# A change to a kernel

A Trainium2 kernel in raw Bass. Each change is traced through the code before it is run; then its result is given, and at the end why.

## The inputs

From the reference program:

~~~python
D_MODEL = 1024
BATCH = 1
SEQ = 512
DEPTH = 1
DEC_BATCH = 8
DEC_SEQ = 1
PAST_LEN = 4096
PAGE_SIZE = 128
N_META = 16
RWKV_WIDTH = D_MODEL // 2
RWKV_HEAD_DIM = 64
RWKV_HEADS = RWKV_WIDTH // RWKV_HEAD_DIM
DECAY_LORA = 64
AAA_LORA = 64
GATE_LORA = 128
SHIFT_WIDTH = 3 * RWKV_WIDTH + DECAY_LORA + AAA_LORA + GATE_LORA
LNX_EPS = 64e-5
RET_WIDTH = D_MODEL // 2
RET_HEADS = 4
RET_KEY_DIM = RET_WIDTH // RET_HEADS
RET_VAL_DIM = RET_WIDTH // RET_HEADS
RET_CHUNK = 128
ROPE_BASE = 10000.0
IN_WIDTH = SHIFT_WIDTH + 4 * RET_WIDTH + 2 * D_MODEL
N_GROUPS = 4
EXPERTS_PER_GROUP = 4
N_EXPERTS = N_GROUPS * EXPERTS_PER_GROUP
TOP_K = 2
EXPERT_FF = 256
RMS_EPS = 1e-6
kernel_name = "rwkv7_retention_hier_moe_step"
F32 = jnp.float32
_drawn_inputs = setup_inputs
def setup_inputs(seed: int = 0) -> dict:
    key = jax.random.key(seed)
    ks = jax.random.split(key, 40)
    n = lambda i, shape, s: jax.random.normal(ks[i], shape, F32) * s
    L = DEPTH
    return {
        'x_prompt': n(0, (BATCH, SEQ, D_MODEL), 1.0),
        'x_sample': n(1, (DEC_BATCH, DEC_SEQ, D_MODEL), 1.0),
        'state_wkv': n(2, (L, DEC_BATCH, RWKV_HEADS, RWKV_HEAD_DIM, RWKV_HEAD_DIM), 1.0),
        'state_shift': n(3, (L, DEC_BATCH, SHIFT_WIDTH), 1.0),
        'state_ret': n(4, (L, DEC_BATCH, RET_HEADS, RET_KEY_DIM, RET_VAL_DIM), 0.5),
        'meta_tokens': n(5, (N_META, D_MODEL), 1.0),
        'norm1_g': 1.0 + n(6, (L, D_MODEL), 0.05),
        'w_in': n(7, (L, D_MODEL, IN_WIDTH), D_MODEL ** -0.5),
        'shift_mu': jax.random.uniform(ks[8], (L, SHIFT_WIDTH), F32),
        'decay_w0': jax.random.uniform(ks[9], (L, RWKV_WIDTH), F32, -6.0, 1.0),
        'decay_up': n(10, (L, DECAY_LORA, RWKV_WIDTH), 0.1),
        'aaa_a0': n(11, (L, RWKV_WIDTH), 0.1),
        'aaa_up': n(12, (L, AAA_LORA, RWKV_WIDTH), 0.5 * AAA_LORA ** -0.5),
        'gate_up': n(13, (L, GATE_LORA, RWKV_WIDTH), GATE_LORA ** -0.5),
        'k_k': 0.85 + n(14, (L, RWKV_WIDTH), 0.05),
        'k_a': 1.0 + n(15, (L, RWKV_WIDTH), 0.05),
        'r_k': n(16, (L, RWKV_HEADS, RWKV_HEAD_DIM), 0.1),
        'lnx_w': 1.0 + n(17, (L, RWKV_WIDTH), 0.05),
        'lnx_b': n(18, (L, RWKV_WIDTH), 0.01),
        'w_branch_a': n(19, (L, RWKV_WIDTH, D_MODEL), RWKV_WIDTH ** -0.5),
        'w_branch_b': n(20, (L, RET_WIDTH, D_MODEL), RET_WIDTH ** -0.5),
        'w_out': n(21, (L, D_MODEL, D_MODEL), D_MODEL ** -0.5),
        'norm2_g': 1.0 + n(22, (L, D_MODEL), 0.05),
        'router_group_w': n(23, (L, D_MODEL, N_GROUPS), D_MODEL ** -0.5),
        'router_group_b': n(24, (L, N_GROUPS), 0.01),
        'router_expert_w': n(25, (L, D_MODEL, N_EXPERTS), D_MODEL ** -0.5),
        'router_expert_b': n(26, (L, N_EXPERTS), 0.01),
        'expert_w_gate': n(27, (L, N_EXPERTS, D_MODEL, EXPERT_FF), D_MODEL ** -0.5),
        'expert_w_up': n(28, (L, N_EXPERTS, D_MODEL, EXPERT_FF), D_MODEL ** -0.5),
        'expert_w_down': n(29, (L, N_EXPERTS, EXPERT_FF, D_MODEL), EXPERT_FF ** -0.5),
        'final_norm_g': 1.0 + n(30, (D_MODEL,), 0.05),
    }
def setup_inputs(seed=0):
    import zlib
    import numpy as np
    out = dict(_drawn_inputs(seed))
    spreads = {}
    factors = {'lnx_b': 5.41, 'router_group_b': 7.312, 'router_expert_b': 8.0}
    for name, (base, spread) in spreads.items():
        noise = np.random.default_rng([zlib.crc32(name.encode()), seed]).standard_normal(out[name].shape)
        drawn = base * np.exp(spread * noise) if base else spread * noise
        out[name] = jnp.asarray(drawn.astype(out[name].dtype))
    for name, factor in factors.items():
        out[name] = (out[name] * factor).astype(out[name].dtype)
    return out
~~~

## The kernel

This version passes the check below. Parts that the changes do not touch are left out, as marked.

~~~python
import math
from contextlib import ExitStack
import numpy as np
import concourse.bass as bass
from concourse import mybir
F32 = mybir.dt.float32
I32 = mybir.dt.int32
BF16 = mybir.dt.bfloat16
ALU = mybir.AluOpType
ACT = mybir.ActivationFunctionType
AX = mybir.AxisListType
P = 128
D = 1024
KD = D // P
META, SEQ, NB = 16, 512, 8
TP = META + SEQ
T = TP + NB
HT = T // 2
PAST = 4096
NP = 4
RH = 4
C = 64
CHUNKS = [(c * C, min(C, TP - c * C)) for c in range((TP + C - 1) // C)]
# ... lines 24 to 30 left out
TT = (T + P - 1) // P
LASTT = T - (TT - 1) * P
# ... lines 33 to 54 left out
CON = {}
_n = 0
for _name, _w in [("ident", P), ("bones", P), ("ones", P), ("tri", P), ("reset", TP), ("lev", len(LEVELS) * H),
                  ("lev0", 2 * H), ("eyeh", H), ("eye", C), ("ai", 2 * C), ("tie", 16),
# ... lines 59 to 61 left out
    CON[_name] = (_n, _w)
    _n += _w
NCON = _n
NKEEP = CON["smask"][0]
NFIRST = CON["ones"][0]
def constants():
    t = np.zeros((P, NCON), np.float32)
    def put(name, a):
        o, w = CON[name]
# ... lines 71 to 77 left out
    pos = np.concatenate([np.arange(TP), np.full(NB, PAST)]).astype(np.float32)
# ... lines 79 to 85 left out
    tok = np.arange(TT)[None, :] * P + p[:, None]
    put("dend", np.stack([np.where(tok < TP, np.exp(np.maximum(TP - 1 - tok, 0) * g), 0) for g in lg], 2))
    put("reset", np.broadcast_to(np.arange(TP) % C != 0, (P, TP)))
    row, col = p % 64, np.arange(C)
# ... lines 90 to 102 left out
    put("valid", tok < T)
# ... lines 104 to 121 left out
def order():
# ... lines 123 to 148 left out
    def prep(c, *what):
        return [(k, c, i) for k, i in what] if c < len(CHUNKS) else []
# ... lines 151 to 172 left out
    def parts(st, n):
        return [("pre", st, i) for i in range(n - 1)] + [st]
    for m in range(8):
        for st in proj(GB0 + m):
            fill += parts(st, PARTS["j_proj"])
        for hf in range(2):
            fill += parts(("j_bb", m, hf), PARTS["j_bb"])
    for m in range(8):
        for st in proj(GA0 + m):
            fill += parts(st, PARTS["j_proj"])
# ... lines 183 to 195 left out
        for _ in range(n):
# ... lines 197 to 209 left out
    def solved(c):
        if c < 0:
            return [], [], [], [], []
        w = CHUNKS[c][1]
# ... lines 214 to 220 left out
        n0, n1, _, _ = VAR[g]
# ... lines 222 to 228 left out
    for c in range(-1, len(CHUNKS) - 1):
        w = CHUNKS[c + 1][1]
        r, sa, y, sb, st = solved(c)
# ... lines 232 to 236 left out
        s += [("wk_a", c + 1)] + take(3, 1)
        s += [("wk_x", c + 1, 2)] + r + take(2, 1)
        s += [("wk_t", c + 1, 2), ("wk_k", c + 1)] + sa + ([("wk_sp", c)] if c >= 0 else [])
        s += ([("wk_e", c + 2)] if c + 2 < len(CHUNKS) else []) + take(2, 1)
        s += [("wk_x", c + 1, 4)] + y + take(1)
        s += [("wk_t", c + 1, 4)] + sb + prep(c + 2, ("wk_p", 0)) + take(2, 1)
        s += [("wk_x", c + 1, 8)] + st + prep(c + 2, ("wk_p", 1)) + take(2, 1)
# ... lines 244 to 249 left out
        if c == len(CHUNKS) - 2:
# ... lines 251 to 256 left out
    r, sa, _, _, st = solved(len(CHUNKS) - 1)
    s += r + take(2, 2) + sa + [("wk_sp", len(CHUNKS) - 1)] + take(2, 2) + st
# ... lines 259 to 277 left out
    for m in range(8):
        s += [("j_out", m, 0)] + ([("tok", 0, m - 1)] if m else [])
    s += [("j_out", 0, 1), ("tok", 0, 7), ("x2", 0)]
    for m in range(1, 8):
        s += [("j_out", m, 1)] + ([("ranked", 0)] if m == 2 else []) + ([("slotted", 0)] if m == 4 else [])
        if m >= 3:
            s += [("tok", 1, k) for k in (range(3) if m == 3 else [m - 1])]
    s += [("tok", 1, 7), ("tok4",), ("route",)]
# ... lines 286 to 304 left out
def hybrid_step(nc, I, O):
    with ExitStack() as ctx:
        E = ctx.enter_context
        sem_names = set()
        def sem(name):
            assert name not in sem_names
            sem_names.add(name)
            return E(nc.semaphore(name))
        NARENA = 51840
        arena = E(nc.sbuf_tensor("arena", [P, NARENA], F32))
        top = [0]
        def at(n, *dims, start=None):
            if start is None:
                start = top[0]
                top[0] += n
            assert start + n <= NARENA, (start, n)
            a = arena[:, start:start + n]
            if len(dims) == 2:
                return a.rearrange("p (a b) -> p a b", a=dims[0])
            if len(dims) == 3:
                return a.rearrange("p (a b c) -> p a b c", a=dims[0], b=dims[1])
            if len(dims) == 4:
                return a.rearrange("p (a b c d) -> p a b c d", a=dims[0], b=dims[1], c=dims[2])
            return a
        con = at(NKEEP)
        vec = at(NVEC)
        vec_end = top[0]
        up_wa = at(512)
        up_g = at(512)
        ab2 = at(NP * 2 * C, NP, 2, C, start=top[0] - 1024)
        kq2 = at(NP * 2 * C, NP, 2, C, start=top[0] - 512)
        u = at(KD * T, KD, T)
        u_end = top[0]
        wt = at(NW * 1024, NW, 8, P)
        ret_o = at(RH * T, RH, T)
        tmp = at(4 * T, 4, T)
        base = top[0]
        con1 = at(NCON - NKEEP)
        ret = at(16 * T, 16, T)
        kv = at(RH * 2 * TT * P, RH, 2, TT * P)
        k_smp = at(512, RH, P)
        sc = at(3 * (TP - RS[1]), 3, TP - RS[1])
        vb = at(512, 4, P)
        s_new = at(RH * 1024, RH, NB, P)
        o_smp = at(512, RH, P)
        o_diag = at(2 * P, 2, P)
        top1 = top[0]
        top[0] = base
        r_f = at(NP * T, NP, T)
        k_f = at(NP * T, NP, T)
        v_f = at(NP * T, NP, T)
        wad = at(T)
        gd = at(T)
        tok2 = at(3 * NP * C, 3, NP, C, start=top[0] - 2 * T)
        tp2 = at(2 * NP * H, 2, NP, H, start=top[0] - 2 * T + 3 * NP * C)
        b_f = at(NP * T, NP, T)
        kk_f = at(NP * T, NP, T)
        w_out = at(KD * KD * P, KD, KD, P, start=base)
        ly = at(NP * T, NP, T)
        g_f = at(NP * T, NP, T)
        bon = at(NP * T, NP, T)
        dif = bon[:, 3, :]
        raw0 = top[0]
        ep = at(2 * NP * (C + 1), 2, NP, C + 1)
        en = at(NP * C, NP, C)
        ar = at(2 * NP * 2 * C, 2, NP, 2, C)
        bk = at(2 * 2 * NP * C, 2, 2, NP, C)
        bkp = at(2 * NP * C, 2, NP, C)
        tp = [at(2 * NP * H, 2, NP, H), tp2]
        ab = [at(NP * 2 * C, NP, 2, C), ab2]
        kq = [at(NP * 2 * C, NP, 2, C), kq2]
        tok = [at(3 * NP * C, 3, NP, C), tok2]
        xl = at(NP * H, NP, H)
        y1 = at(NP * C, NP, C)
        rr = at(NP * C, NP, C)
        sa = at(NP * C, NP, C)
        st = at(2 * NP * C, 2, NP, C)
        stp = at(NP * C, NP, C)
        w_ba = [at(2048, KD // 2, NP, P, start=x) for x in (base - 4 * T - RH * T, raw0)]
        ws = at(2048, NP, NB, 64)
        smp0 = top[0]
        t1 = at(512, NB, 64)
        t2 = at(512, NB, 64)
        wsmp = at(NP * NB, NP, NB)
        top[0] = max(top[0], raw0 + 4096 + 6144)
        mg0 = top[0]
        merged = at(KD * T, KD, T)
        sga = at(KD * T, KD, T)
        raw = at(2 * (T + 1), 2, T + 1, start=mg0 + KD * T)
        rot = at(T, start=mg0 + KD * T)
        sh = at(SHIFT_TILES * 9, SHIFT_TILES, 9)
        eps = at(1)
        lnx_eps = at(1)
        dummy = at(1)
        shs = at(SHIFT_TILES * NB, SHIFT_TILES, NB, start=smp0)
# ... lines 400 to 404 left out
        def cc(name, *dims, rows=P):
            o, w = CON[name]
# ... lines 407 to 416 left out
        psum = E(nc.psum_tensor("psum", [P, 4096], F32))
        def bank(b, n=512, rows=P):
            return psum[0:rows, 512 * b:512 * b + n]
# ... lines 420 to 425 left out
        s_act = sem("s_act")
# ... lines 427 to 456 left out
        s_toks = sem("s_toks")
# ... lines 458 to 464 left out
        s_sa = sem("s_sa")
        s_py = sem("s_py")
        s_y1 = sem("s_y1")
        s_ps = sem("s_ps")
# ... lines 469 to 490 left out
        def cols(hf):
            return slice(hf * HT, (hf + 1) * HT)
        NCH = len(CHUNKS)
# ... lines 494 to 499 left out
        NLEV = [sum(1 for b in LEVELS[1:] if b < w) for _, w in CHUNKS]
        def tiles_of(c):
            w = CHUNKS[c][1]
            return [(p, s, d, slice(64 * s + H * d, 64 * s + H * d + min(w, H)), slice(H * d, H * d + min(w, H)))
                    for p in range(NP) for s in range(2) for d in range(2) if H * d < w]
        LEV0 = [sum(NLEV[:c]) for c in range(NCH)]
        def wk(c, s):
            t0, w = CHUNKS[c]
            return t0, w, slice(64 * s, 64 * s + 64), slice(64 * s, 64 * s + w)
# ... lines 509 to 520 left out
        top[0] = a1 + 6144
# ... lines 522 to 524 left out
        assert top[0] <= raw0 + 4096
# ... lines 526 to 531 left out
        top[0] = mg0 + 6144 + D
# ... lines 533 to 546 left out
        c_w, place, first, d_f, off, row = [at(2 * TT) for _ in range(6)]
# ... lines 548 to 550 left out
        assert top[0] <= mg0 + 2 * KD * T
        top[0] = u_gone
        g_row = at(D)
        ug0 = top[0]
        ue = at(2 * D, 2, KD, P)
        ug = at(2 * D, 2, D)
        assert top[0] <= base
        top[0] = ug0
# ... lines 559 to 572 left out
        assert top[0] <= base, top[0] - base
# ... lines 574 to 592 left out
        u2_dram = nc.dram_tensor("u2_rows", [T, D], F32, kind="Internal").ap()
# ... lines 594 to 610 left out
        d_u2 = sem("d_u2")
        d_x2w = sem("d_x2w")
        d_u2w = [sem(f"d_u2w{i}") for i in range(2)]
# ... lines 614 to 655 left out
        def u2_rows(t):
            return (yo if t // 2 == 1 else u2b)[0:rows_of(t), t % 2, :]
# ... lines 658 to 666 left out
        def ranked(dve, v, run, tt, i):
            t0, t1 = ((0, EARLY), (EARLY, TT))[i]
            rows = slice(t0 * (1 + NG), t1 * (1 + NG))
# ... lines 670 to 678 left out
            other = x.unsqueeze(2).broadcast_to(list(x.shape[:2]) + [4, 4])
            tt(gt[:, rows], other, me, ALU.is_gt)
            tt(eq[:, rows], other, me, ALU.is_equal)
# ... lines 682 to 691 left out
            j = slice(2 * t0, 2 * t1)
# ... lines 693 to 696 left out
        def placed(dve, v, run, tt, i):
            t0, t1 = ((0, EARLY), (EARLY, TT))[i]
            j = slice(2 * t0, 2 * t1)
# ... lines 700 to 703 left out
        def slotted(v, run, i):
            t0, t1 = ((0, EARLY), (EARLY, TT))[i]
            j = slice(2 * t0, 2 * t1)
# ... lines 707 to 753 left out
        def gather(pool, e):
            pool.indirect_dma_start(ug[:, e % 2, :], None, u2_dram, bass.IndirectOffsetOnAxis(ap=ids[:, e:e + 1], axis=0),
# ... lines 756 to 766 left out
        def _(sp):
# ... lines 768 to 774 left out
            def tables():
                for dst, src in ((con[:, NFIRST + P:NKEEP], I["con"][:, NFIRST + P:NKEEP]), (con1, I["con"][:, NKEEP:NCON]), (shs, I["sh0"]), (up_wa, I["up_wa"]),
                                 (up_g, I["up_g"])):
                    sp.dma_start(dst, src).then_inc(s_load2, 16)
# ... lines 779 to 819 left out
            sp.wait_ge(s_ps, 2 * NCH)
            sp.dma_start(w_ba[1], I["w_ba"][4:8].rearrange("m p k c -> p m k c")).then_inc(s_ba[1], 16)
            sp.dma_start(O["wkvp"], st[:, NCH % 2]).then_inc(s_out, 16)
# ... lines 823 to 827 left out
            for i in range(2):
                m = slice(4 * i, 4 * i + 4)
                sp.dma_start(w_out[:, m], I["w_out"][m].rearrange("m p k c -> p m k c")).then_inc(s_wo[i], 16)
                if i == 0:
# ... lines 832 to 834 left out
                    for dst, src in ((wr[:, :, 0:20], I["w_r"]), (bias, I["b_r"])):
                        sp.dma_start(dst, src).then_inc(d_ld, 16)
# ... lines 837 to 843 left out
                sp.dma_start(kv2[h], kv_dram[h, :, :, :]).then_inc(s_rets, 16)
                sp.dma_start(kvt2[h][0:LASTT], kvt_dram[h, :, :, :]).then_inc(s_rets, 16)
            def x2_out(t):
                sp.wait_ge(d_xc, t + 1)
                sp.dma_start(x2_dram[t * P:t * P + rows_of(t), :], x2t[0:rows_of(t), t, :]).then_inc(d_x2w, 16)
            def u2_out(t):
                sp.wait_ge(d_u2, t + 1)
                sp.dma_start(u2_dram[t * P:t * P + rows_of(t), :], u2_rows(t)).then_inc(d_u2w[t % 2], 16)
            for t in range(2):
                x2_out(t)
            for t in range(2):
                u2_out(t)
            job_done(sp, ("j_out", 3, 1))
            load_gu(sp, 2)
            job_done(sp, ("j_out", 5, 1))
            load_dn(sp, 2)
            sp.wait_ge(d_lt, 3)
            load_gu(sp, 3)
            for t in range(2, TT):
                u2_out(t)
            for t in range(2, TT):
                x2_out(t)
        @block.gpsimd
        def _(pool):
            pool.wait_ge(d_u2w[0], 16 * 3)
            pool.wait_ge(d_u2w[1], 16 * 2)
            first_rows(pool, at_first)
        @block.tensor
        def _(pe):
            mm = nc.tensor.matmul
            def open_job(step):
                b, n = SLOT[step]
                if n:
                    pe.wait_ge(s_free[b], n)
                return job_ps(step)
            def products(step, nk, rhs, part=None):
                kind, m, hf = step
                np_ = PARTS.get(kind)
                ps = job_ps(step) if part else open_job(step)
                i = WIDX[step]
                if hf == WTILES[i][2][0] and not part:
                    pe.wait_ge(s_w[i % NW], 16 * (i // NW + 1))
                for k in range(nk) if part is None else range(part * nk // np_, (part + 1) * nk // np_):
# ... lines 887 to 891 left out
                if part is None or part == np_ - 1:
# ... lines 893 to 903 left out
            for step in STEPS:
# ... lines 905 to 913 left out
                elif kind == "pre":
                    if step[1] == ("j_bb", 0, 0):
                        pe.wait_ge(s_on, RH)
                    _, whole_step, part = step
                    products(whole_step, *((KD, u) if whole_step[0] == "j_proj" else (NP, ret_o)), part)
                elif kind in ("j_vt", "j_kt", "j_t4"):
# ... lines 920 to 932 left out
                    else:
                        for t in range(TT - 1):
                            src = ret[:, (8 if kind == "j_vt" else 4) + h, t * P:(t + 1) * P]
                            last = nc.tensor.transpose(bank(bank_of(step))[:, t * P:(t + 1) * P], src, ident)
                    last.then_inc(s_job, 1)
                elif kind == "rs_a":
# ... lines 939 to 943 left out
                    for q in range(2):
                        r = slice(32 * q, 32 * q + LASTT)
# ... lines 946 to 984 left out
                elif kind == "j_lora":
# ... lines 986 to 988 left out
                    rows = {"w": slice(0, 64), "a": slice(64, P), "g": slice(0, P)}[k]
# ... lines 990 to 998 left out
                elif kind == "j_bb":
                    products(step, NP, ret_o, PARTS[kind] - 1)
                elif kind == "wk_a":
                    c = step[1]
                    t0, w, _, _ = wk(c, 0)
                    q = c % 2
                    pe.wait_ge(s_ab, c + 1)
                    if c:
                        pe.wait_ge(s_tri, 3 * c)
                        pe.wait_ge(s_tt, LEV0[c])
                        pe.wait_ge(s_st, c)
                        pe.wait_ge(s_toks, 3 * c)
                    if c >= 2:
                        pe.wait_ge(s_rr, c - 1)
                        pe.wait_ge(s_sa, 2 * c - 2)
                        pe.wait_ge(s_y1, c - 1)
                        pe.wait_ge(s_y, c - 1)
                    for i in range(2):
                        for p in range(NP):
                            for s in range(2):
                                _, _, full, part = wk(c, s)
                                o = psum[part, 1024 + 512 * i + 128 * p:1024 + 512 * i + 128 * p + 128]\
                                    .rearrange("p (a b) -> p a b", a=2)[:, :, 0:w]
                                mm(o, bk[full, q, i, p, 0:w], ar[full, q, p, :, 0:w], start=True, stop=True)
                    n = min(w, H)
                    for p, s, d, g, rd in tiles_of(c):
                        full = slice(64 * s, 64 * s + 64)
                        mm(psum[g, 2048 + H * p:2048 + H * p + n], ar[full, q, p, 0, rd], bk[full, q, 0, p, rd],
                           start=True, stop=True)
                    for p, s, d, g, rd in tiles_of(c):
                        full = slice(64 * s, 64 * s + 64)
                        last = mm(psum[g, 2176 + H * p:2176 + H * p + n], bk[full, q, 0, p, rd], ar[full, q, p, 0, rd],
                                  start=True, stop=True)
                    last.then_inc(s_pab, 1)
                    if c == 0:
                        pe.wait_ge(s_shift, SHIFT_TILES)
                    for i in range(2):
                        b = 7 - i
                        if i == 1:
                            pe.wait_ge(s_abp, 2 * c + 1)
                        for p in range(NP):
                            src = v_f[:, p, t0:t0 + w] if i == 0 else bkp[:, 0, p, 0:w]
                            last = nc.tensor.transpose(bank(b, 512, w)[:, p * P:(p + 1) * P], src, ident)
                        last.then_inc(s_px, 1)
                elif kind == "wk_k":
                    c = step[1]
                    _, w, _, _ = wk(c, 0)
                    pe.wait_ge(s_toks, 3 * c + 1)
# ... lines 1047 to 1050 left out
                elif kind == "wk_x":
# ... lines 1052 to 1057 left out
                    n = min(CHUNKS[c][1], H)
                    for p, s, d, g, rd in tiles_of(c):
                        last = mm(psum[g, 2304 + H * p:2304 + H * p + n], ab[c % 2][g, p, 0, rd], tp[c % 2][g, 0, p, 0:n],
                                  start=True, stop=True)
                    last.then_inc(s_pt, 1)
                elif kind == "wk_t":
# ... lines 1064 to 1066 left out
                    n = min(CHUNKS[c][1], H)
                    if 2 * b < n:
                        for p, s, d, g, rd in tiles_of(c):
                            mm(psum[g, 2560 + H * p:2560 + H * p + n], tp[c % 2][g, 1, p, 0:n], xl[g, p, 0:n],
                               start=True, stop=True)
                    for p, s, d, g, rd in tiles_of(c):
                        last = mm(psum[g, 2688 + H * p:2688 + H * p + n], xl[g, p, 0:n], tp[c % 2][g, 1, p, 0:n],
                                  start=True, stop=True)
                    last.then_inc(s_pr, 1)
                elif kind == "wk_r":
                    c = step[1]
                    q = c % 2
                    pe.wait_ge(s_st, c + 1)
                    pe.wait_ge(s_toks, 3 * c + (5 if c + 1 < NCH else 3))
                    pe.wait_ge(s_tri, 3 * c + 3)
                    if c:
                        pe.wait_ge(s_y, c)
                    for p in range(NP):
                        for s in range(2):
                            _, w, full, part = wk(c, s)
                            mm(psum[part, 3072 + 64 * p:3072 + 64 * p + 64], ar[full, q, p, 0, 0:w], st[full, q, p, :],
                               start=True, stop=False)
                        for s in range(2):
                            _, w, full, part = wk(c, s)
                            last = mm(psum[part, 3072 + 64 * p:3072 + 64 * p + 64], kq[q][part, p, 0, 0:w],
                                      tok[q][part, 0, p, :], start=False, stop=True)
                    last.then_inc(s_psa, 1)
                elif kind == "wk_sa":
                    c = step[1]
                    pe.wait_ge(s_tt, LEV0[c] + NLEV[c])
                    pe.wait_ge(s_rr, c + 1)
                    n = min(CHUNKS[c][1], H)
                    for p, s, d, g, rd in tiles_of(c):
                        if d == 0:
                            last = mm(psum[g, 3328 + 64 * p:3328 + 64 * p + 64], tp[c % 2][g, 1, p, 0:n], rr[g, p, :],
                                      start=True, stop=True)
                    last.then_inc(s_psa, 1)
                elif kind == "wk_y":
                    c = step[1]
                    pe.wait_ge(s_sa, 2 * c + 1)
                    pe.wait_ge(s_tri, 3 * c + 6)
                    for p, s, d, g, rd in tiles_of(c):
                        if d == 0:
                            last = mm(psum[64 * s + H:64 * s + 64, 1536 + 64 * p:1536 + 64 * p + 64], ab[c % 2][g, p, 0, H:C],
                                      sa[g, p, :], start=True, stop=True)
                    last.then_inc(s_py, 1)
                elif kind == "wk_sb":
                    c = step[1]
                    pe.wait_ge(s_y1, c + 1)
                    for p, s, d, g, rd in tiles_of(c):
                        if d == 1:
                            last = mm(psum[g, 3328 + 64 * p:3328 + 64 * p + 64], tp[c % 2][g, 1, p, :], y1[g, p, :],
                                      start=True, stop=True)
                    last.then_inc(s_psa, 1)
                elif kind == "wk_s":
                    c = step[1]
                    q = c % 2
                    pe.wait_ge(s_sa, 2 * c + (2 if CHUNKS[c][1] > H else 1))
                    if c + 1 < NCH:
                        pe.wait_ge(s_toks, 3 * c + 6)
                    for p in range(NP):
                        for s in range(2):
                            _, w, full, part = wk(c, s)
                            mm(psum[full, 3584 + 64 * p:3584 + 64 * p + 64], tok[q][part, 1, p, :], sa[part, p, :],
                               start=True, stop=False)
                        for s in range(2):
                            _, w, full, part = wk(c, s)
                            last = mm(psum[full, 3584 + 64 * p:3584 + 64 * p + 64], tok[q][part, 2, p, :],
                                      tok[q][part, 0, p, :], start=False, stop=True)
                    last.then_inc(s_ps, 1)
                    for p in range(NP):
                        for s in range(2):
                            _, w, full, part = wk(c, s)
                            mm(psum[full, 3072 + 64 * p:3072 + 64 * p + w], st[full, q, p, :], ar[full, q, p, 1, 0:w],
                               start=True, stop=False)
                        for s in range(2):
                            _, w, full, part = wk(c, s)
                            mm(psum[full, 3072 + 64 * p:3072 + 64 * p + w], sa[part, p, :], ab[q][part, p, 1, 0:w],
                               start=False, stop=False)
                        for s in range(2):
                            _, w, full, part = wk(c, s)
                            last = mm(psum[full, 3072 + 64 * p:3072 + 64 * p + w], tok[q][part, 0, p, :],
                                      kq[q][part, p, 1, 0:w], start=False, stop=True)
                    last.then_inc(s_ps, 1)
                elif kind in ("j_sk", "j_sv", "j_sy"):
                    p = step[1]
                    open_job(step)
                    pe.wait_ge(s_smt, 3 * p + {"j_sk": 1, "j_sv": 2, "j_sy": 3}[kind])
                    mm(job_ps(step, 512), bones, (t2 if kind == "j_sv" else t1), start=True, stop=True)\
                        .then_inc(s_job, 1)
                elif kind == "j_mean":
                    n = step[1]
                    open_job(step)
                    pe.wait_ge(s_y, -(-UNITS[n][3] // C) if UNITS[n][3] < T else NCH)
                    if UNITS[n][3] == T:
                        pe.wait_ge(s_ys, NP)
                    mm(un_ps(kind, n), bones, un(ly, n), start=True, stop=True).then_inc(s_job, 1)
                elif kind == "j_var":
                    g = step[1]
                    n0, n1, c0, c1 = VAR[g]
                    ps = open_job(step)
                    pe.wait_ge(s_vsd, n1)
# ... lines 1169 to 1200 left out
                elif kind == "tok":
# ... lines 1202 to 1207 left out
                    for q in range(2):
                        o = 1024 * (q + 1) + P * k
                        t = 2 * g + q
                        last = nc.tensor.transpose(psum[:, o:o + P], u[:, k, t * P:t * P + P], ident)
# ... lines 1212 to 1238 left out
                elif kind == "tok4":
                    for q in range(2):
                        job_read(pe, ("j_out", 6 + q, 1))
                    for k in range(KD):
                        last = nc.tensor.transpose(psum[0:LASTT, P * k:P * k + P], u[:, k, (TT - 1) * P:T], ident)
# ... lines 1244 to 1274 left out
        def _(act):
            own = [0]
            def run(ins, s=None):
                if s is None:
                    own[0] += 1
                    ins.then_inc(s_act, 1)
                    act.wait_ge(s_act, own[0])
                else:
                    ins.then_inc(s, 1)
            def f(out, in_, fn=ACT.Copy, s=None, **kw):
                run(nc.scalar.activation(out, in_, fn, **kw), s)
            act.wait_ge(s_set, 2)
            f(dummy, eps, ACT.Sqrt)
            for step in STEPS:
# ... lines 1289 to 1294 left out
                if kind == "j_norm":
# ... lines 1296 to 1298 left out
                    f(tmp[:, 0, cols(step[2])], job_ps(step), ACT.Sqrt, scale=1.0 / D, bias=eps, s=free)
                elif kind == "j_proj":
# ... lines 1301 to 1317 left out
                    elif m < GB0:
                        f(sga[:, m - GA0, cols(hf)], job_ps(step), ACT.Tanh, scale=0.5, s=free)
                    else:
                        f(merged[:, m - GB0, cols(hf)], job_ps(step), ACT.Tanh, scale=0.5, s=free)
# ... lines 1322 to 1325 left out
                elif kind == "j_t4":
                    h = step[1]
                    job_done(act, step)
                    for r in (slice(0, LASTT), slice(32, 32 + LASTT)):
# ... lines 1330 to 1341 left out
                elif kind == "j_orms":
                    _, h, hf = step
                    job_done(act, step)
                    f(tmp[:, h, cols(hf)], job_ps(step), ACT.Sqrt, scale=1.0 / P, bias=eps, s=free)
# ... lines 1346 to 1360 left out
                    f(tmp[:, step[1], cols(step[2])], job_ps(step), ACT.Sqrt, s=free)
                elif kind == "wk_e":
                    c = step[1]
                    t0, w, _, _ = wk(c, 0)
                    if c == 0:
                        act.wait_ge(s_bont, NP)
                        act.wait_ge(s_st, 1)
                    else:
                        act.wait_ge(s_ab, c)
                    if c >= 2:
                        act.wait_ge(s_sp, c - 1)
                    f(ep[:, c % 2, :, 1:w + 1], ly[:, :, t0:t0 + w], ACT.Exp, scale=-DECAY, s=s_e)
                    f(en[:, :, 0:w], ly[:, :, t0:t0 + w], ACT.Exp, scale=DECAY, s=s_e)
                    if c == 0:
                        f(wsmp, ly[:, :, TP:T], ACT.Exp, scale=-DECAY, s=s_sw)
                elif kind in ("wk_a", "wk_k"):
                    c = step[1]
                    if c >= 2 and kind == "wk_a":
                        act.wait_ge(s_ps, 2 * c - 2)
                    for i in (0, 1) if kind == "wk_a" else (2,):
                        act.wait_ge(s_px, 3 * c + i + 1)
                        for s in range(2):
                            _, w, full, part = wk(c, s)
                            src = bank(6 if i == 1 else 7, 512, w)\
                                .rearrange("t (p s k) -> t p s k", p=NP, s=2)[:, :, s, :]
                            nc.scalar.activation(tok[c % 2][part, i, :, :], src, ACT.Copy).then_inc(s_toks if s else s_act, 1)
                            if s == 0:
                                own[0] += 1
                        act.wait_ge(s_act, own[0])
                elif kind == "wk_r":
                    c = step[1]
                    act.wait_ge(s_psa, 3 * c + 1)
                    f(rr, bank(6, 256).rearrange("t (p k) -> t p k", p=NP), s=s_rr)
                elif kind in ("wk_sa", "wk_sb"):
                    c = step[1]
                    act.wait_ge(s_psa, 3 * c + (2 if kind == "wk_sa" else 3))
                    f(sa, psum[:, 3328:3584].rearrange("t (p k) -> t p k", p=NP), s=s_sa)
                elif kind == "wk_s":
                    c = step[1]
                    t0, w, _, _ = wk(c, 0)
                    act.wait_ge(s_ps, 2 * c + 2)
                    f(ly[:, :, t0:t0 + w], bank(6, 256).rearrange("t (p k) -> t p k", p=NP)[:, :, 0:w], s=s_y)
                elif kind == "j_mean":
                    job_read(act, step)
                    f(un(tmp, step[1]), un(ly, step[1]), ACT.Square, s=s_vsd)
                elif kind == "j_var":
                    job_done(act, step)
                    n0, _, c0, c1 = VAR[step[1]]
                    if step[1] == 2:
                        f(un(tmp, n0), job_ps(step, NP * (c1 - c0)).rearrange("t (p k) -> t p k", p=NP), ACT.Sqrt,
                          scale=1.0 / 64, bias=lnx_eps, s=free)
                    else:
                        f(tmp[:, 0, c0:c1], job_ps(step, c1 - c0), ACT.Sqrt, scale=1.0 / 64, bias=lnx_eps, s=free)
                elif kind == "x2":
                    act.wait_ge(s_out, 16 * (4 + 2 * RH))
                    act.wait_ge(d_x, 1)
# ... lines 1417 to 1421 left out
                    for t in range(2):
                        f(x2t[:, t, :], psum[:, 1024 * (t + 1):1024 * (t + 2)], s=d_xc)
# ... lines 1424 to 1427 left out
                    f(rstd[:, 0:2], ssq[:, 0:2], ACT.Sqrt, scale=1.0 / D, bias=eps2[:, :], s=d_rt)
                    act.wait_ge(d_rc, 1)
                    for t in range(2):
                        f(u2_rows(t), x2t[:, t, :], ACT.Copy, scale=rstd[:, t:t + 1], s=d_u2)
                elif kind == "tok" and step[1] == 1:
                    m = step[2]
                    if m == 0:
                        act.wait_ge(d_lt, 2)
                        f(logt[:, EARLY * P:HT], bank(7)[:, HT:T - EARLY * P])
                    job_read(act, ("j_out", m, 1))
                    f(merged[:, m, cols(0)], u[:, m, cols(1)], ACT.Square, s=d_ss)
                elif kind == "route":
                    act.wait_ge(d_lt, 3)
                    f(logt[:, cols(1)], bank(7, HT), s=d_ltc)
                    src = [psum[:, 1024:2048], psum[:, 2048:3072], psum[0:LASTT, 0:1024]]
                    act.wait_ge(d_lg, 2)
                    sums = bank(6)[:, LG0:LG0 + 32 * TT].rearrange("p (t c) -> p t c", c=32)[:, EARLY:TT, 20]
                    f(rstd[:, EARLY:TT], sums, ACT.Sqrt, scale=1.0 / D, bias=eps2[:, :], s=d_rt)
                    act.wait_ge(d_x, 3)
                    act.wait_ge(d_rc, 2)
                    act.wait_ge(d_u2w[0], 16)
                    for t in range(2, TT):
                        n = rows_of(t)
                        f(u2_rows(t), src[t - 2], ACT.Copy, scale=rstd[0:n, t:t + 1], s=d_u2)
                    for t in range(2, TT):
                        n = rows_of(t)
                        f(x2t[0:n, t, :], src[t - 2], s=d_xc)
                    act.wait_ge(d_ll, 1)
                    f(ex.rearrange("p t r e -> p (t r) e"), ll, ACT.Exp, s=d_ex)
                    job_done(act, ("j_rst", RH - 1))
                    f(ret_st, bank(7).rearrange("p (h v) -> p h v", v=P))
        @block.vector
        def _(dve):
            v = nc.vector
            own = [0]
            counts = {}
            def run(ins, s=None):
                s = s_dve if s is None else s
                counts[s.name] = counts.get(s.name, 0) + 1
                ins.then_inc(s, 1)
                if s.name in alone:
                    dve.wait_ge(s, counts[s.name])
            alone = {x.name for x in (s_dve, s_rc, s_sq, s_set, s_u, s_shift, s_kq, s_vb, s_sn, s_od, s_osq, s_ph, s_kkt,
# ... lines 1471 to 1483 left out
            for step in STEPS:
# ... lines 1485 to 1534 left out
                elif kind == "rs_v":
# ... lines 1536 to 1541 left out
                    for r in (slice(0, LASTT), slice(32, 32 + LASTT)):
                        tt(vb[r], kv[r, h, 1, (TT - 1) * P:TT * P].unsqueeze(1).broadcast_to([LASTT, 4, P]),
                           bc(cc("smask")[r], P), s=s_vb if r.start else None)
                elif kind == "rs_a":
                    h = step[1]
                    dve.wait_ge(s_rsp, h + 1)
                    stt(s_new[:, h].rearrange("p b v -> p (b v)"), s_new[:, h].rearrange("p b v -> p (b v)"),
                        GAMMA[h], psum[:, 3072:4096], ALU.mult, ALU.add, s=s_sn)
# ... lines 1550 to 1572 left out
                elif kind == "phase2":
# ... lines 1574 to 1577 left out
                    run(v.memset(psum[:, 3328:3584], 0.0))
                    run(v.memset(st[:, 0], 0.0), s_st)
# ... lines 1580 to 1589 left out
                elif kind == "scan":
# ... lines 1591 to 1593 left out
                    run(v.tensor_tensor_scan(ly[:, p, 0:TP], cc("reset"), ly[:, p, 0:TP], 0.0, ALU.mult, ALU.add))
# ... lines 1595 to 1613 left out
                elif kind == "wk_p":
                    _, c, i = step
                    q = c % 2
                    t0, w, _, _ = wk(c, 0)
                    x = slice(t0, t0 + w)
                    if i == 0:
                        dve.wait_ge(s_e, 2 * c + 2)
                    if i == 2 and c >= 2:
                        dve.wait_ge(s_ps, 2 * c - 2)
                    if i < 2:
                        tt(bk[:, q, i, :, 0:w], (b_f, k_f)[i][:, :, x], en[:, :, 0:w])
                    elif i == 2:
                        stt(ar[:, q, :, 0, 0:w], kk_f[:, :, x], -1.0, ep[:, q, :, 0:w], ALU.mult, ALU.mult)
                    else:
                        tt(ar[:, q, :, 1, 0:w], r_f[:, :, x], ep[:, q, :, 1:w + 1], s=s_ab)
                elif kind == "wk_d":
                    _, c, i = step
                    q = c % 2
                    _, w, _, _ = wk(c, 0)
                    if c and i == 0:
                        dve.wait_ge(s_px, 3 * c)
                    tt(bkp[:, i, :, 0:w], bk[:, q, i, :, 0:w], bc(ep[:, q, :, w], w), s=s_abp)
                elif kind == "wk_a":
                    c = step[1]
                    t0, w, _, _ = wk(c, 0)
                    dve.wait_ge(s_pab, c + 1)
                    if c >= 2:
                        dve.wait_ge(s_ps, 2 * c - 2)
                    tpc = tp[c % 2]
                    b2 = bank(2).rearrange("t (p a k) -> t p a k", p=NP, a=2)
                    ai = pairs(cc("ai", 2, C)[:, :, 0:w])
# ... lines 1645 to 1649 left out
                    tt(ab[c % 2][:, :, :, 0:w], b2[:, :, :, 0:w], ai, s=s_tri)
                elif kind == "wk_x":
                    _, c, b = step
                    l = LEVELS.index(b)
                    _, w, _, _ = wk(c, 0)
                    dve.wait_ge(s_pt, LEV0[c] + l)
                    n = min(w, H)
                    tt(xl[:, :, 0:n], psum[:, 2304:2432].rearrange("t (p k) -> t p k", p=NP)[:, :, 0:n],
                       pairs(cc("lev", 5, H)[:, l, 0:n]), s=s_xl)
                    if b == 2:
                        tt(kq[c % 2][:, :, :, 0:w], bank(3).rearrange("t (p a k) -> t p a k", p=NP, a=2)[:, :, :, 0:w],
                           pairs(cc("ai", 2, C)[:, :, 0:w]), s=s_tri)
                elif kind == "wk_t":
                    _, c, b = step
                    l = LEVELS.index(b)
                    _, w, _, _ = wk(c, 0)
# ... lines 1666 to 1670 left out
                elif kind == "wk_y":
# ... lines 1672 to 1674 left out
                    tt(y1, psum[:, 1536:1792].rearrange("t (p k) -> t p k", p=NP), rr, ALU.add, s=s_y1)
                elif kind == "wk_sp":
                    c = step[1]
                    q = c % 2
                    tt(stp, st[:, q], bc(ep[:, q, :, CHUNKS[c][1]], C), s=s_sp)
                elif kind == "wk_s":
                    c = step[1]
                    q = c % 2
                    dve.wait_ge(s_ps, 2 * c + 1)
                    tt(st[:, 1 - q], bank(7, 256).rearrange("t (p k) -> t p k", p=NP), stp, ALU.add, s=s_st)
# ... lines 1685 to 1818 left out
        def blocks(e):
            x = [(P * e + BLOCK * c) // CAP for c in range(P // BLOCK)]
            if x[0] == x[1] and x[2] == x[3]:
                return [(slice(64 * c, 64 * c + 64), x[2 * c]) for c in range(2)]
            return [(slice(BLOCK * c, BLOCK * c + BLOCK), x[c]) for c in range(P // BLOCK)]
# ... lines 1824 to 1834 left out
        with nc.Fori(0, rounds) as r:
# ... lines 1836 to 1838 left out
            with nc.Block(no_gpsimd_drain=True) as block:
# ... lines 1840 to 1911 left out
                def _(pe):
                    mm = nc.tensor.matmul
                    def to_channels(e):
# ... lines 1915 to 1917 left out
                        for k in range(KD):
                            last = nc.tensor.transpose(psum[:, P * k:P * (k + 1)], ug[:, e % 2, P * k:P * (k + 1)], ident)
# ... lines 1920 to 1923 left out
                    def gate_up(i):
# ... lines 1925 to 1931 left out
                        for k in range(KD):
                            for part, x in blocks(i):
                                last = mm(bank(2 + i % 2)[part], ue[:, i % 2, k, part], w_gu[x % NWE][:, k, :],
# ... lines 1935 to 1943 left out
                    def down(e):
# ... lines 1945 to 1951 left out
                        if e == NPASS - 1:
                            at_least(pe, z_add[0], 1, 1)
                            for q in range(2):
                                for f in range(2):
                                    for part, x in blocks(e):
                                        last = mm(bank(down_bank(e) + q)[part], hht(e)[:, f, part],
# ... lines 1958 to 1960 left out
                        for f in range(2):
                            for q in range(2):
                                for part, x in blocks(e):
                                    last = mm(bank(down_bank(e) + q)[part], hht(e)[:, f, part],
# ... lines 1965 to 1989 left out
                def _(act):
# ... lines 1991 to 1996 left out
                    def hidden_out(e):
# ... lines 1998 to 2000 left out
                        a(hht(e).rearrange("p f t -> p (f t)"), bank(4, 256), ACT.Copy).then_inc(q_hte, 1)
                    def rows_out(e):
# ... lines 2003 to 2008 left out
                        a(yo[:, e % 2, :], psum[:, o:o + 1024], ACT.Copy, scale=w_s[:, e:e + 1]).then_inc(q_yo, 1)
                    squares = [0]
                    def square(t):
# ... lines 2012 to 2019 left out
                        a(junk[0:n], x, ACT.Square, scale=D ** -0.5, accum_out=fs[0:n, t:t + 1]).then_inc(z_ss, 1)
# ... lines 2021 to 2057 left out
                    a(junk[:, 0:512], x[:, 0:512], ACT.Square, scale=D ** -0.5,
                      accum_out=fs[:, TT + LATE:TT + LATE + 1]).then_inc(z_hs, 1)
                    at_least(act, z_add[LATE - 1], 1, 1)
                    a(junk[:, 512:1024], x[:, 512:1024], ACT.Square, scale=D ** -0.5,
# ... lines 2062 to 2067 left out
                def _(dve):
# ... lines 2069 to 2071 left out
                    def rows_in(e):
                        at_least(dve, q_tr, NPASS, e + 1)
                        tt(ue[:, e % 2], psum[:, 0:1024].rearrange("p (k t) -> p k t", k=KD),
# ... lines 2075 to 2102 left out
                    def summed(j):
# ... lines 2104 to 2106 left out
                        v.scalar_tensor_tensor(late[:, j, :], psum[:, o:o + 1024], w_s[:, e:e + 1], late[:, j, :], ALU.mult,
# ... lines 2108 to 2226 left out
~~~

## The check

Each version is built for the chip and then run in the instruction-level simulator with its race detector on. The run must end, and the outputs must be finite and agree with the reference within bounds. A version can fail by a data race, a semaphore race, a deadlock, NaN or inf, wrong values, a read of memory that it has not written, or a refusal by the build. The simulator fills memory that was never written with NaN and refuses most reads of bytes that still belong to an earlier tile.

## Change 1, to the kernel above

~~~diff
--- before.py
+++ after.py
@@ -355,7 +355,8 @@
         v_f = at(NP * T, NP, T)
         wad = at(T)
         gd = at(T)
-        tok2 = at(3 * NP * C, 3, NP, C, start=top[0] - 2 * T)
+        tokv2 = at(NP * C, NP, C, start=top[0] - 2 * T)
+        tk2 = at(2 * NP * C, 2, NP, C, start=top[0] - 2 * T + NP * C)
         tp2 = at(2 * NP * H, 2, NP, H, start=top[0] - 2 * T + 3 * NP * C)
         b_f = at(NP * T, NP, T)
         kk_f = at(NP * T, NP, T)
@@ -373,11 +374,12 @@
         tp = [at(2 * NP * H, 2, NP, H), tp2]
         ab = [at(NP * 2 * C, NP, 2, C), ab2]
         kq = [at(NP * 2 * C, NP, 2, C), kq2]
-        tok = [at(3 * NP * C, 3, NP, C), tok2]
+        tokv = [at(NP * C, NP, C), tokv2]
+        tk = [at(2 * NP * C, 2, NP, C), tk2]
+        sv = [at(2 * NP * C, 2, NP, C, start=x) for x in (None, CON["reset"][0])]
         xl = at(NP * H, NP, H)
         y1 = at(NP * C, NP, C)
         rr = at(NP * C, NP, C)
-        sa = at(NP * C, NP, C)
         st = at(2 * NP * C, 2, NP, C)
         stp = at(NP * C, NP, C)
         w_ba = [at(2048, KD // 2, NP, P, start=x) for x in (base - 4 * T - RH * T, raw0)]
@@ -1015,11 +1017,13 @@
                         pe.wait_ge(s_y, c - 1)
                     for i in range(2):
                         for p in range(NP):
-                            for s in range(2):
-                                _, _, full, part = wk(c, s)
-                                o = psum[part, 1024 + 512 * i + 128 * p:1024 + 512 * i + 128 * p + 128]\
-                                    .rearrange("p (a b) -> p a b", a=2)[:, :, 0:w]
-                                mm(o, bk[full, q, i, p, 0:w], ar[full, q, p, :, 0:w], start=True, stop=True)
+                            for a in range(2):
+                                for s in range(2):
+                                    full = wk(c, s)[2]
+                                    b, part = (i, wk(c, s)[3]) if a == 0 else (s, wk(c, s ^ i)[3])
+                                    o = 1024 + 512 * b + 128 * p + 64 * a
+                                    mm(psum[part, o:o + w], bk[full, q, i, p, 0:w], ar[full, q, p, a, 0:w],
+                                       start=True, stop=True)
                     n = min(w, H)
                     for p, s, d, g, rd in tiles_of(c):
                         full = slice(64 * s, 64 * s + 64)
@@ -1089,7 +1093,7 @@
                         for s in range(2):
                             _, w, full, part = wk(c, s)
                             last = mm(psum[part, 3072 + 64 * p:3072 + 64 * p + 64], kq[q][part, p, 0, 0:w],
-                                      tok[q][part, 0, p, :], start=False, stop=True)
+                                      tokv[q][part, p, :], start=False, stop=True)
                     last.then_inc(s_psa, 1)
                 elif kind == "wk_sa":
                     c = step[1]
@@ -1108,7 +1112,7 @@
                     for p, s, d, g, rd in tiles_of(c):
                         if d == 0:
                             last = mm(psum[64 * s + H:64 * s + 64, 1536 + 64 * p:1536 + 64 * p + 64], ab[c % 2][g, p, 0, H:C],
-                                      sa[g, p, :], start=True, stop=True)
+                                      sv[c % 2][g, s, p, :], start=True, stop=True)
                     last.then_inc(s_py, 1)
                 elif kind == "wk_sb":
                     c = step[1]
@@ -1126,27 +1130,19 @@
                         pe.wait_ge(s_toks, 3 * c + 6)
                     for p in range(NP):
                         for s in range(2):
-                            _, w, full, part = wk(c, s)
-                            mm(psum[full, 3584 + 64 * p:3584 + 64 * p + 64], tok[q][part, 1, p, :], sa[part, p, :],
-                               start=True, stop=False)
+                            full = wk(c, s)[2]
+                            last = mm(psum[full, 3584 + 64 * p:3584 + 64 * p + 64], tk[q][:, s, p, :], sv[q][:, s, p, :],
+                                      start=True, stop=True)
+                    last.then_inc(s_ps, 1)
+                    w = CHUNKS[c][1]
+                    for p in range(NP):
+                        o = slice(3072 + 64 * p, 3072 + 64 * p + w)
                         for s in range(2):
-                            _, w, full, part = wk(c, s)
-                            last = mm(psum[full, 3584 + 64 * p:3584 + 64 * p + 64], tok[q][part, 2, p, :],
-                                      tok[q][part, 0, p, :], start=False, stop=True)
-                    last.then_inc(s_ps, 1)
-                    for p in range(NP):
+                            full = wk(c, s)[2]
+                            mm(psum[full, o], st[full, q, p, :], ar[full, q, p, 1, 0:w], start=True, stop=False)
                         for s in range(2):
-                            _, w, full, part = wk(c, s)
-                            mm(psum[full, 3072 + 64 * p:3072 + 64 * p + w], st[full, q, p, :], ar[full, q, p, 1, 0:w],
-                               start=True, stop=False)
-                        for s in range(2):
-                            _, w, full, part = wk(c, s)
-                            mm(psum[full, 3072 + 64 * p:3072 + 64 * p + w], sa[part, p, :], ab[q][part, p, 1, 0:w],
-                               start=False, stop=False)
-                        for s in range(2):
-                            _, w, full, part = wk(c, s)
-                            last = mm(psum[full, 3072 + 64 * p:3072 + 64 * p + w], tok[q][part, 0, p, :],
-                                      kq[q][part, p, 1, 0:w], start=False, stop=True)
+                            full = wk(c, s)[2]
+                            last = mm(psum[full, o], sv[q][:, s, p, :], (ab, kq)[s][q][:, p, 1, 0:w], start=False, stop=True)
                     last.then_inc(s_ps, 1)
                 elif kind in ("j_sk", "j_sv", "j_sy"):
                     p = step[1]
@@ -1377,13 +1373,20 @@
                     c = step[1]
                     if c >= 2 and kind == "wk_a":
                         act.wait_ge(s_ps, 2 * c - 2)
+                    q = c % 2
+                    if kind == "wk_a" and CHUNKS[c][1] < C:
+                        f(tk[q], tk[q], ACT.Copy, scale=0.0)
                     for i in (0, 1) if kind == "wk_a" else (2,):
                         act.wait_ge(s_px, 3 * c + i + 1)
+                        w = CHUNKS[c][1]
+                        src = bank(6 if i == 1 else 7, 512, w).rearrange("t (p s k) -> t p s k", p=NP, s=2)
                         for s in range(2):
-                            _, w, full, part = wk(c, s)
-                            src = bank(6 if i == 1 else 7, 512, w)\
-                                .rearrange("t (p s k) -> t p s k", p=NP, s=2)[:, :, s, :]
-                            nc.scalar.activation(tok[c % 2][part, i, :, :], src, ACT.Copy).then_inc(s_toks if s else s_act, 1)
+                            part, other = wk(c, s)[3], wk(c, 1 - s)[3]
+                            if i == 0:
+                                nc.scalar.activation(sv[q][other, s, :, :], src[:, :, s, :], ACT.Copy).then_inc(s_act, 1)
+                                own[0] += 1
+                            dst = (tokv[q][part, :, :], tk[q][part, s, :, :], tk[q][other, s, :, :])[i]
+                            nc.scalar.activation(dst, src[:, :, s, :], ACT.Copy).then_inc(s_toks if s else s_act, 1)
                             if s == 0:
                                 own[0] += 1
                         act.wait_ge(s_act, own[0])
@@ -1394,7 +1397,10 @@
                 elif kind in ("wk_sa", "wk_sb"):
                     c = step[1]
                     act.wait_ge(s_psa, 3 * c + (2 if kind == "wk_sa" else 3))
-                    f(sa, psum[:, 3328:3584].rearrange("t (p k) -> t p k", p=NP), s=s_sa)
+                    for s in range(2):
+                        full = wk(c, s)[2]
+                        f(sv[c % 2][full, s, :, :], psum[full, 3328:3584].rearrange("t (p k) -> t p k", p=NP),
+                          s=s_sa if s else None)
                 elif kind == "wk_s":
                     c = step[1]
                     t0, w, _, _ = wk(c, 0)
~~~

### Trace

**Step 1, hunks in order.**
- Allocation: `tok2` becomes `tokv2` and `tk2`; `tok` becomes `tokv` and `tk`. `sv` is new, with slot 1 at arena offset `CON["reset"][0]`, and `sa` is gone.
- PE `wk_a`: the first products are split per `a`, with new bank and partition choices in banks 2 and 3.
- PE `wk_r`, `wk_y`: operands renamed to `tokv` and `sv`.
- PE `wk_s`: the state product and the y product contract over 128 partitions, from `tk`, `sv`, `ab`, `kq`.
- ACT `wk_a`/`wk_k`: extra copies into `sv`, new destinations, and a zeroing of `tk` on a short chunk.
- ACT `wk_sa`/`wk_sb`: one copy becomes two, with `s_act` then `s_sa`.

**Step 2, space.** `tokv2` takes 256 words and `tk2` 512, which is the old 768, so `tp2` still starts where `tk2` ends. In the raw area, with H = 32, the sum to `wsmp` was 10152 words. It is now 10152 + 512 - 256 = 10408. The line `max(top[0], raw0 + 4096 + 6144)` gave 10240, so `mg0` moves by 168 words, or 672 bytes. The arena limit is 51840 words. `NVEC`, `NW` and some constants are left out, so the total cannot be formed. The printed later layouts are bounded by `mg0`, `base` or `raw0` and move with them. A small risk remains.

**Step 3, sv[1] over the reset table.** Constant offsets are 0, 128, 256, 384, then `reset` at 512 with width 528. The slot needs 2*4*64 = 512 words, so it fits inside the table. Could a reader still need it? The printed reader is `tensor_tensor_scan(ly..., cc("reset"), ...)`. `wk_e` for c = 0 consumes the scanned `ly`, and `s_e`, `s_ab` and `s_px` carry the order forward to ACT's `wk_a` of c = 1, its first writer. No printed line reads `reset` later.

**Step 4, wk_a placement.** For a = 0, `b = i` and part is head s, as before. For a = 1:
- i=0, s=0 goes to bank 2, rows of half 0.
- i=0, s=1 goes to bank 3, half 1.
- i=1, s=0 goes to bank 2, half 1.
- i=1, s=1 goes to bank 3, half 0.

So `ab[:, p, 1]` holds head 0's b-product in half 0 and its k-product in half 1. `kq[:, p, 1]` holds head 1's b-product in half 1 and its k-product in half 0. Both are masked by the same `pairs(cc("ai", ...))`, so the masks still suit. Every bank 2 and 3 write precedes `s_pab`, which DVE awaits.

**Step 5, sv and tk against those operands.** v of head s goes to `sv[other, s]` and sa to `sv[full, s]`. The b-transpose (i=1) goes to `tk[part, s]` and the k-transpose (i=2) to `tk[other, s]`. The state product is b·sa plus k·v over 128 rows, equal to the removed pair. The y product takes `ab` for s=0 and `kq` for s=1, and the halves agree with step 4. Nothing is swapped.

**Step 6, the short chunk.** Chunk 8 has w = 16 and q = 0. Rows 16–63 and 80–127 of `sv[0]` v-halves hold chunk 6 values, which are finite. `tk[0]` is zeroed by `f(tk[q], tk[q], ACT.Copy, scale=0.0)` before its new rows arrive, so stale rows meet zeros. For y, DVE writes all 128 partitions of `ab` and `kq`; rows past 15 against columns 0–15 lie below the causal mask and become zero. The stale PSUM under the mask is finite. `sa` rows past 15 come from columns cleared by `v.memset(psum[:, 3328:3584], 0.0)` or earlier chunks. No NaN route appears.

**Step 7, overwrites.** ACT at c >= 2 waits `s_ps` 2c - 2, after both product groups of chunk c - 2; at c = 8 this is 14. That covers old readers of `sv`, `tk` and `tokv`. The zeroing also reads chunk 6's `tk`, whose `s_toks` writes PE awaited (3*6 + 6 = 24) before those products, so the chain orders it. `f` without s then waits on `s_act`.

**Step 8, counts.** For i = 0, `s_act` gains three (both `sv` copies and the s=0 `tokv`) and `own` gains three; `s_toks` gains one. For i = 1 and 2 the counts are one and one. `wk_sa` adds one to `s_act`, waited, and one to `s_sa`, so 2c + 1 and 2c + 2 hold. PE's `s_sa` wait in `wk_s` lies behind ACT's `s_act` waits, so the v-halves and the s=0 half of `tk` have landed. `wk_r` awaits `s_toks` 3c + 5, or 27 at c = 8, both beyond ACT's wait for i = 0. `wk_sb` rewrites `sv` only after `s_psa` 3c + 3, behind `wk_y` through `s_py` and `s_y1`.

**Step 9, accumulation.** In y, `start=True` on quadrants 0–1 and on 2–3, then the 128-row product adds to each. Different halves are different zero regions, and p = 1 opens only after p = 0 is closed. The state product is one matmul with start and stop. `s_ps` still rises twice.

**Step 10, row tiles.** Does the new placement put two row tiles into one bank and quadrant? For i = 1, each p issues: row 0 to bank 3 half 0; row 64 to bank 3 half 1; row 0 to bank 2 half 1; row 64 to bank 3 half 0. The next p begins with row 0 to bank 3 half 0. The last two neighbours are different 64-row tiles writing the same bank and quadrants with no wait. The Trainium skill's PSUM page says such TensorE writes may collide and software must keep them apart. In the old loop head s always went from row half s to partition half s. This is a genuine exposure on silicon. The addresses are disjoint and both writes sit on one queue, where the TensorE page gives program-order start and completion. An address-based race detector would see no overlap; whether the check models row-tile collisions is not shown.

**Step 11, legality.** ACT copies start at partitions 0 or 64, read PSUM, write SBUF. Matmul operands share start partition 0 in the new 128-row products of `wk_s`, and outputs start at 0 or 64. PE never writes SBUF. Shapes w×4×64 agree on both sides.

**Step 12, weighing.** Values, counts and buffer reuse close. Two risks stay open: the row-tile meeting in bank 3, first met at chunk 0, and the arena growth of 168 words. The riskiest new access that closes is the chunk 8 full-height read of `tk` and `sv`, closed by the `scale=0.0` line. The forecast is a pass, with a PSUM conflict as the chief alternative.

Verdict before the run: it passes the check (chance of passing: 60 in 100).

### Result

The version failed with a data race.

~~~text
PsumBankConflict: PSUM bank conflict (core 0): PE WRITE(psum) and the earlier PE WRITE(psum) both use PSUM bank 2, partitions 64-95, and nothing orders them: the earlier instruction is PE instruction #694 and engine PE is only synchronized with PE instructions through #668. PSUM collision: two Tensor Engine matmuls from different row tiles (stationary operands at SBUF partitions 64 and 0, tiling mode 64x64) write the same PSUM bank quadrant (partitions 64-127 and 64-127) without ordering. The PE array runs different row tiles of one tiling mode concurrently; on trn2 this is NRT error 1004 (PSUM_COLLISION) at 4 or more fp32 columns per matmul and silently wrong sums at 1-2 columns.
Prior Instruction I-1418 :  PE Matmult out=[dt.float32@psum_set+263552:[[4096, 64], [1, 64]]] in=[dt.float32@arena_set+3351565:[[51840, 64], [1, 64]], dt.float32@arena_set+3352397:[[51840, 64], [1, 64]]] start_tensor_calc=True stop_tensor_calc=True tile_size=(64, 64) tile_position=(64, 64) 
Current Instruction I-1423 :  PE Matmult out=[dt.float32@psum_set+263232:[[4096, 64], [1, 64]]] in=[dt.float32@arena_set+33485:[[51840, 64], [1, 64]], dt.float32@arena_set+34701:[[51840, 64], [1, 64]]] start_tensor_calc=True stop_tensor_calc=True tile_size=(64, 64) tile_position=(0, 64) 
~~~

## Trying a fix

Step 10 found this fault. Here I-1418 (`i=0, a=0, p=3, s=1`, row 64) and I-1423 (`i=1, a=1, p=0, s=0`, row 0) share bank 2, partitions 64-127. A completion wait must separate straight from crossed products; `s_pab` can carry it, without a new semaphore.

~~~diff
--- before.py
+++ after.py
@@ -1016,13 +1016,15 @@
                         pe.wait_ge(s_y1, c - 1)
                         pe.wait_ge(s_y, c - 1)
-                    for i in range(2):
+                    for i, a in ((0, 0), (1, 0), (0, 1), (1, 1)):
+                        if i and a:
+                            last.then_inc(s_pab, 1)
+                            pe.wait_ge(s_pab, 2 * c + 1)
                         for p in range(NP):
-                            for a in range(2):
-                                for s in range(2):
-                                    full = wk(c, s)[2]
-                                    b, part = (i, wk(c, s)[3]) if a == 0 else (s, wk(c, s ^ i)[3])
-                                    o = 1024 + 512 * b + 128 * p + 64 * a
-                                    mm(psum[part, o:o + w], bk[full, q, i, p, 0:w], ar[full, q, p, a, 0:w],
-                                       start=True, stop=True)
+                            for s in range(2):
+                                full = wk(c, s)[2]
+                                b, part = (i, wk(c, s)[3]) if a == 0 else (s, wk(c, s ^ i)[3])
+                                o = 1024 + 512 * b + 128 * p + 64 * a
+                                last = mm(psum[part, o:o + w], bk[full, q, i, p, 0:w], ar[full, q, p, a, 0:w],
+                                          start=True, stop=True)
                     n = min(w, H)
                     for p, s, d, g, rd in tiles_of(c):
@@ -1643,5 +1645,5 @@
                     c = step[1]
                     t0, w, _, _ = wk(c, 0)
-                    dve.wait_ge(s_pab, c + 1)
+                    dve.wait_ge(s_pab, 2 * c + 2)
                     if c >= 2:
                         dve.wait_ge(s_ps, 2 * c - 2)
~~~

The first three groups keep row half s on partition half s. `s_pab` reaches 2c + 1 when they finish, and the crossed products start only then, in two different regions. DVE waits for 2c + 2, which covers them. The failing version already reached simulation, so its arena assertions held. The risks are a left-out waiter on `s_pab` with the old count, and the change from 64-row to 128-row products inside `wk_s`. Chance of passing: 77 in 100.

The patched version passed the check.

The run bears out the forecast: straight and crossed products no longer collide, and the 64-row and 128-row products in `wk_s` raise nothing; no chip ran it. This cures the fault and keeps the new layout. Given up is overlap before the crossed group. The wait also covers the (0, 1) group, which uses neither crossed region. That no left-out line counts `s_pab` was assumed. "must separate" holds only for a straight and a crossed product on one bank and quadrant: the (0, 0) products of s=1 in bank 2 and the (1, 0) products of s=0 in bank 3, each against the crossed ones there.

## Why change 1 failed

The deciding rule is in the message and the Trainium skill's PSUM page: different row tiles of one tiling mode may not write one bank and quadrant at once, and software must order them. Before the change, every product here took its rows and its output from the same half s, so each region kept one row tile. On a chip the hazard is real: these matmuls are 64 columns wide, and the page measured error 1004 from 4 columns.

The trace in hindsight. Step 10 found the right mechanism; Step 12 left it open and still forecast a pass. It set "program-order start and completion" against the PSUM page's rule, though the TensorE page says matmuls on different row tiles run concurrently. Its remark that "whether the check models row-tile collisions is not shown" was true of the printed check; the result shows that the check counts a PSUM bank conflict as a data race. Disjoint addresses do not help, because the guard is bank and quadrant.

The pair it named lies in bank 3 within i=1, while the reported collision comes earlier, across the step from i=0 to i=1. Step 4 had already given both placements: "For a = 0, `b = i` and part is head s", and, for a=1, "i=1, s=0 goes to bank 2, half 1". Writing the row tile beside each would have shown it. Step 11's "read PSUM" is not true of every ACT copy: the one with `scale=0.0` reads `tk` in SBUF, on which nothing turns.

The patched version puts a wait between both such pairs, in bank 2 and in bank 3.

To carry over. When a change sends matmul outputs to another partition half or bank, list each one's stationary start partition beside its bank and quadrant, and require a wait or an explicit drain wherever two different row tiles of one tiling mode meet, across outer loop trips as well.
